# A change to a kernel

A Trainium2 kernel in Tile. Each change is traced through the code before it is run; then its result is given, and at the end why.

## The inputs

From the reference program:

~~~python
D_MODEL = 1024
BATCH = 1
SEQ = 1024
DEPTH = 1
PLE_DIM = 256
D_MIX = D_MODEL
RET_HEADS = 4
RET_HEAD_DIM = 128
RET_WIDTH = RET_HEADS * RET_HEAD_DIM
RET_CHUNK = 128
MLA_HEADS = 8
MLA_NOPE_DIM = 64
MLA_ROPE_DIM = 32
MLA_QK_DIM = MLA_NOPE_DIM + MLA_ROPE_DIM
MLA_V_DIM = 64
MLA_WIDTH = MLA_HEADS * MLA_V_DIM
MLA_Q_LORA = 384
MLA_KV_LORA = 256
Q_BLOCK = 128
IN_COLS = 4 * RET_WIDTH + MLA_Q_LORA + MLA_KV_LORA + MLA_ROPE_DIM
D_FF = ((8 * D_MODEL // 3 + 255) // 256) * 256
ROPE_BASE = 10000.0
EPS = 1e-6
kernel_name = "hybrid_retention_mla_parallel_heads"
_drawn_inputs = setup_inputs
def setup_inputs(seed: int = 0) -> dict:
    key = jax.random.key(seed)
    ks = jax.random.split(key, 24)
    L = DEPTH
    def nrm(k, shape, fan_in):
        return jax.random.normal(k, shape, jnp.float32) * (fan_in ** -0.5)
    def gain(k, shape):
        return 1.0 + 0.05 * jax.random.normal(k, shape, jnp.float32)
    return {
        "x": jax.random.normal(ks[0], (BATCH, SEQ, D_MODEL), jnp.float32),
        "p": jax.random.normal(ks[1], (DEPTH, BATCH, SEQ, PLE_DIM), jnp.float32),
        "positions": jnp.broadcast_to(jnp.arange(SEQ, dtype=jnp.int32)[None], (BATCH, SEQ)),
        "pre_mix_norm": gain(ks[2], (L, D_MODEL)),
        "w_in": nrm(ks[3], (L, D_MODEL, IN_COLS), D_MODEL),
        "ret_gn_w": gain(ks[4], (L, RET_WIDTH)),
        "mla_q_norm": gain(ks[5], (L, MLA_Q_LORA)),
        "w_uq": nrm(ks[6], (L, MLA_Q_LORA, MLA_HEADS * MLA_QK_DIM), MLA_Q_LORA),
        "mla_kv_norm": gain(ks[7], (L, MLA_KV_LORA)),
        "w_ukv": nrm(ks[8], (L, MLA_KV_LORA, MLA_HEADS * (MLA_NOPE_DIM + MLA_V_DIM)), MLA_KV_LORA),
        "w_o": nrm(ks[9], (L, D_MIX, D_MODEL), D_MIX),
        "post_mix_norm": gain(ks[10], (L, D_MODEL)),
        "pre_ffn_norm": gain(ks[11], (L, D_MODEL)),
        "w_gate": nrm(ks[12], (L, D_MODEL, D_FF), D_MODEL),
        "w_up": nrm(ks[13], (L, D_MODEL, D_FF), D_MODEL),
        "w_down": nrm(ks[14], (L, D_FF, D_MODEL), D_FF),
        "post_ffn_norm": gain(ks[15], (L, D_MODEL)),
        "w_ple_proj": nrm(ks[16], (L, PLE_DIM, D_MODEL), PLE_DIM),
        "ple_norm": gain(ks[17], (L, D_MODEL)),
        "w_ple_gate": nrm(ks[18], (L, D_MODEL, D_MODEL), D_MODEL),
        "b_ple_gate": 0.02 * jax.random.normal(ks[19], (L, D_MODEL), jnp.float32),
    }
def setup_inputs(seed=0):
    import zlib
    import numpy as np
    out = dict(_drawn_inputs(seed))
    spreads = {}
    factors = {'mla_q_norm': 6.877,
     'mla_kv_norm': 4.89,
     'ple_norm': 3.624,
     'b_ple_gate': 8.0,
     'ret_gn_w': 8.0}
    for name, (base, spread) in spreads.items():
        noise = np.random.default_rng([zlib.crc32(name.encode()), seed]).standard_normal(out[name].shape)
        drawn = base * np.exp(spread * noise) if base else spread * noise
        out[name] = __import__('jax').numpy.asarray(drawn.astype(out[name].dtype))
    for name, factor in factors.items():
        out[name] = (out[name] * factor).astype(out[name].dtype)
    return out
~~~

## The kernel

This version passes the check below. Parts that the changes do not touch are left out, as marked.

~~~python
import math
from contextlib import ExitStack
import numpy as np
import concourse.bass as bass
import concourse.tile as tile
from concourse import mybir
from concourse._compat import with_exitstack
F32 = mybir.dt.float32
F32R = mybir.dt.float32r
I32 = mybir.dt.int32
AF = mybir.ActivationFunctionType
ALU = mybir.AluOpType
PSUM = bass.MemoryType.PSUM
DRAM = bass.MemoryType.DRAM
P = 128
S = 1024
D = 1024
NT = S // P
EPS = 1e-6
RH, RD = 4, 128
NH, NOPE, ROPE, VD = 8, 64, 32, 64
QK = NOPE + ROPE
QL, KVL = 384, 256
AW = QL + KVL + ROPE
AC = AW // 2
DFF = 2816
NF = DFF // P
GRP = 2
PLE = 256
SC = 1.0 / math.sqrt(QK)
def _f32(v):
    return float(np.float32(v))
def _pieces(v, bits, n):
    out = []
    for _ in range(n - 1):
        e = math.floor(math.log2(abs(v)))
        q = 2.0 ** (e - bits + 1)
        out.append(math.floor(v / q) * q)
        v -= out[-1]
    return out + [_f32(v)]
TWO_PI = _pieces(2.0 * math.pi, 11, 3)
MAGIC = 1.5 * 2.0**23
MAGIC_HI = MAGIC * 4096.0
PI_LO = float(np.nextafter(np.float32(math.pi), np.float32(0)))
@with_exitstack
def hybrid_layer(ctx: ExitStack, tc: tile.TileContext, a: dict, out: bass.AP):
    nc = tc.nc
    act, dve, pool, pe, sp = nc.scalar, nc.vector, nc.gpsimd, nc.tensor, nc.sync
    const = ctx.enter_context(tc.tile_pool(name="const", bufs=1))
    big = ctx.enter_context(tc.tile_pool(name="big", bufs=1))
    small = ctx.enter_context(tc.tile_pool(name="small", bufs=4))
    dram = ctx.enter_context(tc.tile_pool(name="dram", bufs=1, space=DRAM))
    ps = ctx.enter_context(tc.tile_pool(name="ps", bufs=2, space=PSUM))
    def ps2(name):
        return ps.tile([P, 2 * 512], F32, tag="s", name=name)
    def ps1(name, tag="t"):
        return ps.tile([P, 512], F32, tag=tag, name=name)
    def split(hi, lo, src, scale=None):
        if scale is None:
            act.copy(out=hi, in_=src)
            dve.tensor_tensor(out=lo, in0=src, in1=hi.bitcast(F32), op=ALU.subtract)
        else:
            act.activation(hi, src, AF.Copy, scale=scale)
            dve.scalar_tensor_tensor(
                out=lo, in0=src, scalar=scale, in1=hi.bitcast(F32), op0=ALU.mult, op1=ALU.subtract
            )
    def products(dst, terms):
        n = 3 * len(terms)
        m = 0
        for wh, wl, xh, xl in terms:
            for l, r in ((wh, xh), (wh, xl), (wl, xh)):
                pe.matmul(dst, l, r, start=(m == 0), stop=(m == n - 1))
                m += 1
    def slot(ring, src, n=S, name="w"):
        raw = raws.tile([P, S], F32, tag="raw", name=f"raw_{name}")[:, :n]
        sp.dma_start(out=raw, in_=src)
        hi = ring.tile([P, S], F32R, tag="whi", name=f"hi_{name}")[:, :n]
        lo = ring.tile([P, S], F32R, tag="wlo", name=f"lo_{name}")[:, :n]
        split(hi, lo, raw)
        return hi, lo
    def ring(stack, name, n):
        return scoped(stack, name, n)
    def scoped(stack, name, bufs=1):
        return stack.enter_context(tc.tile_pool(name=name, bufs=bufs, reuse_waits="tile"))
    def cload(src, shape, name, dt=F32):
        t = const.tile(shape, dt, name=name)
        sp.dma_start(out=t, in_=src)
        return t
    def rsqrt(dst, src, scale):
        dve.tensor_scalar(out=dst, in0=src, scalar1=scale, scalar2=EPS, op0=ALU.mult, op1=ALU.add)
        n = dst.shape[-1]
        pool.tensor_tensor(out=dst, in0=dst, in1=mhalf[:, :n], op=ALU.pow)
    def bcast(stack_pool, src, name):
        t = stack_pool.tile([P, D], F32, name=name, bufs=1)
        sp.dma_start(out=t, in_=src.broadcast_to([P, D]))
        return t
    ident = cload(a["ident"], [P, P], "ident")
    mhalf = const.tile([P, 32], F32, name="mhalf")
    pool.memset(mhalf, -0.5)
    bh = big.tile([P, 8, S], F32R, name="bh")
    bl = big.tile([P, 8, S], F32R, name="bl")
    kd = [dram.tile([NH * NOPE, S], F32, name=f"kd{i}") for i in range(2)]
    qd = [dram.tile([NH * NOPE, S], F32, name=f"qd{i}") for i in range(2)]
    qrd = [dram.tile([NH * ROPE, S], F32, name=f"qrd{i}") for i in range(2)]
    krd = [dram.tile([ROPE, S], F32, name=f"krd{i}") for i in range(2)]
    vd = dram.tile([NH, P, NT, 2 * VD], F32, name="vd")
    md = dram.tile([RH, P, S], F32, name="md")
    hd = dram.tile([S, D], F32, name="hd")
    ed = dram.tile([S, D], F32, name="ed")
    raws = scoped(ctx, "raws", 3)
    stk = ExitStack()
    tabs = scoped(stk, "tabs")
    tcos, tsin, ang = [tabs.tile([P, S], F32, name=n) for n in ("tcos", "tsin", "ang")]
    st_a = ExitStack()
    r1 = ring(st_a, "r1", 4)
    tb = scoped(st_a, "tb")
    pw = scoped(st_a, "pw")
    st_c = ExitStack()
    pa = scoped(st_c, "pa")
    wpre = bcast(pa, a["w_pre"], "wpre")
    cq = pa.tile([P, NT, AW], F32, name="cq")
    wah = pw.tile([P, 8, AW], F32R, tag="hi", name="wah")
    wal = pw.tile([P, 8, AW], F32R, tag="lo", name="wal")
    def to_features(src, t):
        ts = slice(t * P, (t + 1) * P)
        for c in range(2):
            pt = ps1("ptf")
            for i in range(4):
                k = 4 * c + i
                pe.transpose(pt[:, i * P : (i + 1) * P], src[:, k * P : (k + 1) * P], ident)
            v = pt.rearrange("p (k n) -> p k n", k=4)
            split(bh[:, 4 * c : 4 * c + 4, ts], bl[:, 4 * c : 4 * c + 4, ts], v)
    def norm_in(t):
        ts = slice(t * P, (t + 1) * P)
        xt = pa.tile([P, D], F32, name="xt", bufs=2)
        sp.dma_start(out=xt, in_=a["x"][ts])
        ss = small.tile([P, 1], F32, name="ss")
        act.activation(bl[:, :, ts], xt.rearrange("p (k n) -> p k n", k=8), AF.Square, accum_out=ss)
        rsqrt(ss, ss, 1.0 / D)
        dve.scalar_tensor_tensor(out=xt, in0=xt, scalar=ss, in1=wpre, op0=ALU.mult, op1=ALU.mult)
        to_features(xt, t)
    norm_in(0)
    for k in range(8):
        rawa = raws.tile([P, S], F32, tag="raw", name=f"ra{k}")[:, :AW]
        sp.dma_start(out=rawa, in_=a["w_a"][k])
        split(wah[:, k, :], wal[:, k, :], rawa)
    def rotary(ang, kh, kl):
        dve.tensor_scalar(out=kh, in0=ang, scalar1=_f32(0.5 / math.pi), scalar2=MAGIC_HI, op0=ALU.mult, op1=ALU.add)
        dve.tensor_scalar(out=kh, in0=kh, scalar1=-MAGIC_HI, scalar2=None, op0=ALU.add)
        dve.scalar_tensor_tensor(out=kl, in0=ang, scalar=_f32(0.5 / math.pi), in1=kh, op0=ALU.mult, op1=ALU.subtract)
        dve.tensor_scalar(out=kl, in0=kl, scalar1=MAGIC, scalar2=None, op0=ALU.add)
        dve.tensor_scalar(out=kl, in0=kl, scalar1=-MAGIC, scalar2=None, op0=ALU.add)
        for c in TWO_PI:
            for k in (kh, kl):
                dve.scalar_tensor_tensor(out=ang, in0=k, scalar=-c, in1=ang, op0=ALU.mult, op1=ALU.add)
        dve.tensor_scalar(out=ang, in0=ang, scalar1=PI_LO, scalar2=-PI_LO, op0=ALU.min, op1=ALU.max)
        act.activation(kh, ang, AF.Sin)
        dve.scalar_tensor_tensor(out=ang, in0=ang, scalar=-1.0, in1=ang, op0=ALU.mult, op1=ALU.min)
        dve.tensor_scalar(out=ang, in0=ang, scalar1=_f32(math.pi / 2), scalar2=None, op0=ALU.add)
        act.activation(kl, ang, AF.Sin)
    for t in range(NT):
        if t:
            norm_in(t)
        pt = ps2(f"pa{t}")
        ca, cb = pt[:, 0:AC], pt[:, 512 : 512 + AC]
        for c, dst in ((0, ca), (1, cb)):
            products(
                dst,
                [
                    (bh[:, k, t * P : (t + 1) * P], bl[:, k, t * P : (t + 1) * P],
                     wah[:, k, c * AC : (c + 1) * AC], wal[:, k, c * AC : (c + 1) * AC])
# ... lines 172 to 174 left out
        sst = small.tile([P, 3], F32, name="sst")
        dst = cq[:, t, :]
# ... lines 177 to 181 left out
        fac = small.tile([P, 2], F32, name="fac")
# ... lines 183 to 187 left out
        act.copy(out=dst[:, QL + KVL :], in_=cb[:, QL - AC + KVL : AC])
    RA, HR = RD // 2, ROPE // 2
    invr = cload(a["inv_r"], [P, 1], "invr")
    posb = raws.tile([P, S], I32, tag="raw", name="posb")
    sp.dma_start(out=posb, in_=a["pos_row"].broadcast_to([P, S]))
    dve.tensor_scalar(out=ang, in0=posb, scalar1=invr, scalar2=None, op0=ALU.mult)
    rotary(ang, tsin, tcos)
    dve.tensor_scalar(out=tsin[RA:], in0=tsin[RA:], scalar1=-1.0, scalar2=None, op0=ALU.mult)
    posi = tb.tile([P, NT], I32, name="posi")
    sp.dma_start(out=posi, in_=a["pos"])
    inv = tb.tile([P, HR], F32, name="inv")
    sp.dma_start(out=inv, in_=a["inv_m"].broadcast_to([P, HR]))
    posf = tb.tile([P, NT], F32, name="posf")
    dve.tensor_copy(out=posf, in_=posi)
    angm, sin, cos = [tb.tile([P, NT, HR], F32, name=n) for n in ("angm", "msin", "mcos")]
# ... lines 203 to 209 left out
    mc = tb.tile([P, NT, ROPE], F32, name="mc")
    ms = tb.tile([P, NT, ROPE], F32, name="ms")
# ... lines 212 to 215 left out
    kr = tb.tile([P, NT, ROPE], F32, name="kr")
    kr2 = tb.tile([P, NT, ROPE], F32, name="kr2")
# ... lines 218 to 224 left out
    cth = pw.tile([P, 8, AW], F32R, tag="hi", name="cth").rearrange("p a b -> p (a b)")[:, : 5 * S].rearrange(
        "p (b n) -> p b n", b=5)
    ctl = pw.tile([P, 8, AW], F32R, tag="lo", name="ctl").rearrange("p a b -> p (a b)")[:, : 5 * S].rearrange(
        "p (b n) -> p b n", b=5)
    for hf in range(2):
        for b in (3, 4, 0, 1, 2):
# ... lines 231 to 235 left out
            split(cth[:, b, cs], ctl[:, b, cs], pt, w)
    st_c.close()
    pq = scoped(st_a, "pq")
    def stage(name):
        return (pq.tile([P, S], F32R, name="sth", bufs=2), pq.tile([P, S], F32R, name="stl", bufs=2))
    def store(dst, hl, rows):
        for d, s in zip(dst, hl):
            sp.dma_start(out=d, in_=s[:rows].bitcast(F32))
    hl = stage("kr")
    pt = ps2("pkr")
# ... lines 246 to 249 left out
    wkvs = [slot(r1, a["w_ukv"][k], name=f"kv{k}") for k in range(2)]
    for j in range(NH // 2):
        pt = ps2(f"pk{j}")
        for hf in range(2):
            cs = slice(hf * 512, (hf + 1) * 512)
            products(pt[:, cs], [(wkvs[k][0][:, j * P : (j + 1) * P], wkvs[k][1][:, j * P : (j + 1) * P],
                                  cth[:, 3 + k, cs], ctl[:, 3 + k, cs]) for k in range(2)])
# ... lines 257 to 259 left out
    for t in range(NT):
        pt = ps1("pv", "o")
        ts = slice(t * P, (t + 1) * P)
        products(pt, [(cth[:, 3 + k, ts], ctl[:, 3 + k, ts], wkvs[k][0][:, 512:], wkvs[k][1][:, 512:]) for k in range(2)])
        vs = pq.tile([P, NH, 2 * VD], F32R, name="vs", bufs=2)
        split(vs[:, :, :VD], vs[:, :, VD:], pt.rearrange("p (h d) -> p h d", h=NH))
        sp.dma_start(out=vd[:, :, t, :].rearrange("h p d -> p h d"), in_=vs.bitcast(F32))
    wqs = [slot(r1, a["w_uq"][k], 768, name=f"q{k}") for k in range(3)]
    for j in range(NH // 2):
        pt = ps2(f"pq{j}")
        for hf in range(2):
            cs = slice(hf * 512, (hf + 1) * 512)
            products(pt[:, cs], [(wqs[k][0][:, j * P : (j + 1) * P], wqs[k][1][:, j * P : (j + 1) * P],
                                  cth[:, k, cs], ctl[:, k, cs]) for k in range(3)])
# ... lines 274 to 276 left out
    qr = pq.tile([P, NT, NH * ROPE], F32, name="qr")
    for u in range(NT // 2):
        pt = ps1("pqr", "o")
        for i in range(2):
            t = 2 * u + i
            ts = slice(t * P, (t + 1) * P)
            products(pt[:, i * 256 : (i + 1) * 256],
                     [(cth[:, k, ts], ctl[:, k, ts], wqs[k][0][:, 512:], wqs[k][1][:, 512:]) for k in range(3)])
        q2 = pq.tile([P, 2, NH * ROPE], F32, name="q2", bufs=2)
# ... lines 286 to 298 left out
        pt = ps2("pqt")
# ... lines 300 to 304 left out
    r1 = ring(stk, "r1b", 9)
    pr = scoped(stk, "pr", 2)
# ... lines 307 to 309 left out
    dmask = pr.tile([P, RH, P], F32, name="dmask", bufs=1)
    sp.dma_start(out=dmask, in_=a["dmask"])
    g_ret = [1.0 - 2.0 ** (-5.0 - h) for h in range(RH)]
    for j in range(RH // 2):
        wv = [slot(r1, a["w_ret"][j, 0, c], name=f"v{j}{c}") for c in range(2)]
        vt = pr.tile([P, NT, 2 * RD], F32, name="vt", bufs=1)
# ... lines 316 to 327 left out
        wk = [[slot(r1, a["w_ret"][j, n, c], name=f"r{j}{n}{c}") for c in range(2)] for n in (1, 2, 3)]
        for hh in range(2):
            h = 2 * j + hh
            def proj(n, hf, name):
                pt = ps1(name)
                cs = slice(hf * 512, (hf + 1) * 512)
                products(pt, [(wk[n][k // 4][0][:, (k % 4) * 256 + hh * P : (k % 4) * 256 + (hh + 1) * P],
                               wk[n][k // 4][1][:, (k % 4) * 256 + hh * P : (k % 4) * 256 + (hh + 1) * P],
                               bh[:, k, cs], bl[:, k, cs]) for k in range(8)])
                return pt
            rprev = None
            for hf in range(2):
                cs = slice(hf * 512, (hf + 1) * 512)
                qk = []
                for n, nm in ((0, "q"), (1, "k")):
                    pt = proj(n, hf, f"p{nm}{h}{hf}")
                    o = pr.tile([P, 512], F32, name=f"{nm}T")
                    t2 = pr.tile([P, 512], F32, name="rt")
# ... lines 346 to 352 left out
                sg = pr.tile([P, 512], F32, name="sg")
# ... lines 354 to 358 left out
                sT = pr.tile([P, 4, P], F32, name="sT")
# ... lines 360 to 365 left out
                kz = pr.tile([P, 512], F32, name="kz")
# ... lines 367 to 372 left out
                for c in range(4):
# ... lines 374 to 376 left out
                    rn = pr.tile([P, P], F32, name="rn", bufs=10)
# ... lines 378 to 390 left out
                st = small.tile([P, 4, 6], F32, name="gst")
                mv = small.tile([P, 4, 2], F32, name="gmv")
# ... lines 393 to 397 left out
                f = small.tile([P, 4], F32, name="gf")
# ... lines 399 to 402 left out
                gn = pr.tile([P, 512], F32, name="gn")
# ... lines 404 to 413 left out
    for h in range(RH):
        raw = raws.tile([P, S], F32, tag="raw", name=f"mr{h}")
        sp.dma_start(out=raw, in_=md[h])
        split(bh[:, h, :], bl[:, h, :], raw)
    stk.close()
    st2 = ExitStack()
    pm = scoped(st2, "pm", 2)
    r2 = ring(st2, "r2", 2)
    cmask = pm.tile([P, S], F32, name="cmask", bufs=1)
    sp.dma_start(out=cmask, in_=a["cmask"])
    for h in range(NH):
        qk = []
        for nope, rope, nm in ((qd, qrd, "q"), (kd, krd, "k")):
            for i in range(2):
                t = pm.tile([P, S], F32R, name=f"{nm}{i}")
                sp.dma_start(out=t[:NOPE].bitcast(F32), in_=nope[i][h * NOPE : (h + 1) * NOPE])
                sp.dma_start(out=t[NOPE:QK].bitcast(F32),
                             in_=rope[i][h * ROPE : (h + 1) * ROPE] if nm == "q" else rope[i])
                qk.append(t[:QK])
        qh, ql, kh_, kl_ = qk
        vt = pm.tile([P, NT, 2 * VD], F32R, name="vt2")
        sp.dma_start(out=vt.bitcast(F32), in_=vd[h])
        for gg in range(2):
            po = ps1("po", "o")
            for g in (2 * gg, 2 * gg + 1):
                pb = []
                for i in (2 * g, 2 * g + 1):
                    n = (i + 1) * P
                    c1 = slice(i * P, (i + 1) * P)
# ... lines 443 to 450 left out
                    nm = small.tile([P, 1], F32, name="nm")
# ... lines 452 to 454 left out
                    pr_ = pm.tile([P, S], F32, name="pr", bufs=4)
                    rs = small.tile([P, 1], F32, name="rs")
                    act.activation(pr_[:, :n].rearrange("p (c n) -> p c n", c=nc_), sv, AF.Exp, bias=nm, scale=-1.0,
                                   accum_out=rs)
                    ri = small.tile([P, 1], F32, name="ri")
# ... lines 460 to 463 left out
                for jj in range(g + 1):
# ... lines 465 to 471 left out
                    th = pm.tile([P, 512], F32R, name="th", bufs=4)[:, :nn]
                    tl = pm.tile([P, 512], F32R, name="tl", bufs=4)[:, :nn]
# ... lines 474 to 482 left out
            cs = slice(gg * 512, (gg + 1) * 512)
            ot = pm.tile([P, 512], F32, name="ot")
            act.copy(out=ot[:64], in_=po[64:])
            os_ = pm.tile([P, 512], F32, name="os")
            rows = slice((h % 2) * 64, (h % 2) * 64 + 64)
            dve.tensor_tensor(out=os_[rows], in0=po[:64], in1=ot[:64], op=ALU.add)
            split(bh[rows, 4 + h // 2, cs], bl[rows, 4 + h // 2, cs], os_[rows])
    wple = bcast(pm, a["w_plen"], "wple")
    wp = [slot(r2, a["w_pp"][k], name=f"pp{k}") for k in range(2)]
    pth = [pm.tile([P, S], F32R, name=f"pth{k}", bufs=1) for k in range(2)]
    ptl = [pm.tile([P, S], F32R, name=f"ptl{k}", bufs=1) for k in range(2)]
    for k in range(2):
        raw = raws.tile([P, S], F32, tag="raw", name=f"rp{k}")
        sp.dma_start(out=raw, in_=a["pT"][k])
        split(pth[k], ptl[k], raw)
    for t in range(NT):
        ts = slice(t * P, (t + 1) * P)
        pt = ps2("ple")
        for c in range(2):
            cs = slice(c * 512, (c + 1) * 512)
            products(pt[:, cs], [(pth[k][:, ts], ptl[k][:, ts], wp[k][0][:, cs], wp[k][1][:, cs]) for k in range(2)])
        es = pm.tile([P, D], F32, name="es")
        ss = small.tile([P, 1], F32, name="ess")
        act.activation(es, pt, AF.Square, accum_out=ss)
        rsqrt(ss, ss, 1.0 / D)
        es2 = pm.tile([P, D], F32, name="es")
        dve.scalar_tensor_tensor(out=es2, in0=pt, scalar=ss, in1=wple, op0=ALU.mult, op1=ALU.mult)
        sp.dma_start(out=ed[ts], in_=es2)
    st2.close()
    st3 = ExitStack()
    r3 = ring(st3, "r3", 8)
    p3 = scoped(st3, "p3", 2)
    wpm = bcast(p3, a["w_post"], "wpm")
    wpf = bcast(p3, a["w_pref"], "wpf")
    wo = [slot(r3, a["w_o"][k], name=f"o{k}") for k in range(8)]
    for t in range(NT):
        ts = slice(t * P, (t + 1) * P)
        xt = p3.tile([P, D], F32, name="xt3")
        sp.dma_start(out=xt, in_=a["x"][ts])
        pt = ps2("po3")
        for c in range(2):
            cs = slice(c * 512, (c + 1) * 512)
            products(pt[:, cs], [(bh[:, k, ts], bl[:, k, ts], wo[k][0][:, cs], wo[k][1][:, cs]) for k in range(8)])
        ht = p3.tile([P, D], F32, name="ht")
        ss = small.tile([P, 1], F32, name="s3")
        act.activation(ht, pt, AF.Square, accum_out=ss)
        rsqrt(ss, ss, 1.0 / D)
        ht = p3.tile([P, D], F32, name="ht")
        dve.scalar_tensor_tensor(out=ht, in0=pt, scalar=ss, in1=wpm, op0=ALU.mult, op1=ALU.mult)
        dve.tensor_tensor(out=ht, in0=ht, in1=xt, op=ALU.add)
        sp.dma_start(out=hd[ts], in_=ht)
        hn = p3.tile([P, D], F32, name="hn")
        ss = small.tile([P, 1], F32, name="s3")
        act.activation(hn, ht, AF.Square, accum_out=ss)
        rsqrt(ss, ss, 1.0 / D)
        hn = p3.tile([P, D], F32, name="hn")
# ... lines 539 to 541 left out
    st5 = ExitStack()
    pacc = scoped(st5, "pacc")
    acc = [pacc.tile([P, D], F32, name=f"acc{t}") for t in range(NT)]
    st4 = ExitStack()
    r4 = ring(st4, "r4", 7)
    p4 = scoped(st4, "p4", 1)
    groups = [list(range(i, min(i + GRP, NF))) for i in range(0, NF, GRP)]
    def gate_up(f):
        w = [slot(r4, a[n][f], name=f"{n}{f}") for n in ("w_gate", "w_up")]
        pts = []
        for (wh, wl) in w:
            pt = ps2("gu")
            for hf in range(2):
                cs = slice(hf * 512, (hf + 1) * 512)
                products(pt[:, cs], [(wh[:, k * P : (k + 1) * P], wl[:, k * P : (k + 1) * P], bh[:, k, cs], bl[:, k, cs])
                                     for k in range(8)])
            pts.append(pt)
            if len(pts) == 1:
                sg = p4.tile([P, S], F32, name="sg4", bufs=2)
                act.activation(sg, pt, AF.Silu)
        dve.tensor_tensor(out=sg, in0=pts[1], in1=sg, op=ALU.mult)
        ah = p4.tile([P, S], F32R, name="ah", bufs=GRP + 1)
        al = p4.tile([P, S], F32R, name="al", bufs=GRP + 1)
        split(ah, al, sg)
        return ah, al
    def down(gi, aa):
        wd = [slot(r4, a["w_down"][f], name=f"d{f}") for f in groups[gi]]
        for t in range(NT):
            ts = slice(t * P, (t + 1) * P)
            for c in range(2):
                cs = slice(c * 512, (c + 1) * 512)
                pt = ps1("pd", "o")
                products(pt, [(ah[:, ts], al[:, ts], wd[i][0][:, cs], wd[i][1][:, cs]) for i, (ah, al) in enumerate(aa)])
                if gi == 0:
                    act.copy(out=acc[t][:, cs], in_=pt)
                else:
                    dve.tensor_tensor(out=acc[t][:, cs], in0=pt, in1=acc[t][:, cs], op=ALU.add)
    pend = None
    for gi, fs in enumerate(groups):
# ... lines 581 to 588 left out
    r5 = ring(st5, "r5", 8)
    p5 = scoped(st5, "p5", 2)
    wpo = bcast(p5, a["w_postf"], "wpo")
    bg = bcast(p5, a["b_pg"], "bg")
    wg = [slot(r5, a["w_pg"][k], name=f"pg{k}") for k in range(8)]
    for t in range(NT):
        ts = slice(t * P, (t + 1) * P)
        h1 = p5.tile([P, D], F32, name="h1")
        sp.dma_start(out=h1, in_=hd[ts])
        z = p5.tile([P, D], F32, name="z")
        ss = small.tile([P, 1], F32, name="s5")
        act.activation(z, acc[t], AF.Square, accum_out=ss)
        rsqrt(ss, ss, 1.0 / D)
        dve.scalar_tensor_tensor(out=acc[t], in0=acc[t], scalar=ss, in1=wpo, op0=ALU.mult, op1=ALU.mult)
        dve.tensor_tensor(out=acc[t], in0=acc[t], in1=h1, op=ALU.add)
        to_features(acc[t], t)
    for t in range(NT):
        ts = slice(t * P, (t + 1) * P)
        et = p5.tile([P, D], F32, name="h1")
        sp.dma_start(out=et, in_=ed[ts])
        pt = ps2("pg")
# ... lines 610 to 612 left out
        z = p5.tile([P, D], F32, name="z")
        dve.tensor_tensor(out=z, in0=pt, in1=bg, op=ALU.add)
        act.activation(z, z, AF.Sigmoid)
        pool.tensor_tensor(out=z, in0=z, in1=et, op=ALU.mult)
        dve.tensor_tensor(out=z, in0=z, in1=acc[t], op=ALU.add)
        sp.dma_start(out=out[ts], in_=z)
    st5.close()
def _constants():
    f = np.float32
    inv = [(f(1.0) / np.power(f(10000.0), np.arange(n, dtype=f) / f(n))).astype(f) for n in (RD // 2, ROPE // 2)]
    lg = np.log(f(1.0) - np.power(f(2.0), f(-5.0) - np.arange(RH, dtype=f)).astype(f)).astype(f)
    j = np.arange(P, dtype=f)
    dec = np.exp(-(j[:, None, None] + 1) * lg[None, :, None].astype(np.float64)) * RD**-0.5
    dmask = np.where(j[None, None, :] >= j[:, None, None], dec, 0.0).astype(f)
    zeta = (np.exp((P - 1 - j)[:, None] * lg[None, :].astype(np.float64)) * RD**-0.5).astype(f)
    xi = np.exp((j + 1)[:, None] * lg[None, :]).astype(f)
    cmask = np.zeros((P, S), f)
    cmask[:, S - P :] = np.where(j[None, :] <= j[:, None], 0.0, -1e30)
    return {
        "inv_r": np.concatenate([inv[0], inv[0]])[:, None], "inv_m": inv[1][None], "dmask": dmask, "zeta": zeta, "xi": xi, "cmask": cmask,
        "ident": np.eye(P, dtype=f),
    }
def _layout(i):
    c = np.ascontiguousarray
    x = i["x"][0]
    w_in = i["w_in"][0]
    rw = RH * RD
    ret = np.stack([w_in[:, n * rw : (n + 1) * rw] for n in (2, 0, 1, 3)])
    ret = ret.reshape(4, 2, 4, P, 2, 2 * RD).transpose(4, 0, 1, 3, 2, 5).reshape(2, 4, 2, P, S)
    uq = i["w_uq"][0].reshape(3, P, NH, QK)
    uq = np.concatenate([uq[..., :NOPE].reshape(3, P, -1), uq[..., NOPE:].reshape(3, P, -1)], -1)
    ukv = i["w_ukv"][0].reshape(2, P, NH, NOPE + VD)
    ukv = np.concatenate([ukv[..., :NOPE].reshape(2, P, -1), ukv[..., NOPE:].reshape(2, P, -1)], -1)
    def cols(v, n):
        return c(v.reshape(n, P).T)
    def ff(w):
        return c(w.reshape(8, P, NF, P).transpose(2, 1, 0, 3).reshape(NF, P, S))
    return {
# ... lines 651 to 654 left out
        "w_a": c(w_in[:, 4 * rw :]).reshape(8, P, AW), "w_ret": c(ret), "w_uq": c(uq), "w_ukv": c(ukv),
# ... lines 656 to 660 left out
def kernel(**inputs):
# ... lines 662 to 666 left out
    for name, v in host.items():
        arrays[f"in_{name}"] = v
        args[name] = nc.dram_tensor(f"in_{name}", v.shape, mybir.dt.from_np(v.dtype), kind="ExternalInput").ap()
    out = nc.dram_tensor("out_0", (S, D), F32, kind="ExternalOutput").ap()
# ... lines 671 to 675 left out
~~~

## The check

Each version is built for the chip and then run in the instruction-level simulator with its race detector on. The run must end, and the outputs must be finite and agree with the reference within bounds. A version can fail by a data race, a semaphore race, a deadlock, NaN or inf, wrong values, a read of memory that it has not written, or a refusal by the build. The simulator fills memory that was never written with NaN and refuses most reads of bytes that still belong to an earlier tile. Tile gives a tile its slot at its first write; tiles of one tag take their slots in the order in which the code first writes them, while other ready work may be reordered; a deadlock over slots is found when the kernel is built.

## Change 1, to the kernel above

~~~diff
--- before.py
+++ after.py
@@ -26,6 +26,8 @@
 DFF = 2816
 NF = DFF // P
 GRP = 2
+NSLOT = 8
+AB = 3
 PLE = 256
 SC = 1.0 / math.sqrt(QK)
 def _f32(v):
@@ -51,10 +53,11 @@
     small = ctx.enter_context(tc.tile_pool(name="small", bufs=4))
     dram = ctx.enter_context(tc.tile_pool(name="dram", bufs=1, space=DRAM))
     ps = ctx.enter_context(tc.tile_pool(name="ps", bufs=2, space=PSUM))
+    psf = ctx.enter_context(tc.tile_pool(name="psf", bufs=1, space=PSUM))
     def ps2(name):
         return ps.tile([P, 2 * 512], F32, tag="s", name=name)
     def ps1(name, tag="t"):
-        return ps.tile([P, 512], F32, tag=tag, name=name)
+        return (ps if tag == "t" else psf).tile([P, 512], F32, tag=tag, name=name)
     def split(hi, lo, src, scale=None):
         if scale is None:
             act.copy(out=hi, in_=src)
@@ -71,15 +74,14 @@
             for l, r in ((wh, xh), (wh, xl), (wl, xh)):
                 pe.matmul(dst, l, r, start=(m == 0), stop=(m == n - 1))
                 m += 1
-    def slot(ring, src, n=S, name="w"):
+    def pair(name):
+        return (ring.tile([P, S], F32R, tag="hi", name=f"hi_{name}"), ring.tile([P, S], F32R, tag="lo", name=f"lo_{name}"))
+    def slot(src, n=S, name="w"):
         raw = raws.tile([P, S], F32, tag="raw", name=f"raw_{name}")[:, :n]
-        sp.dma_start(out=raw, in_=src)
-        hi = ring.tile([P, S], F32R, tag="whi", name=f"hi_{name}")[:, :n]
-        lo = ring.tile([P, S], F32R, tag="wlo", name=f"lo_{name}")[:, :n]
-        split(hi, lo, raw)
-        return hi, lo
-    def ring(stack, name, n):
-        return scoped(stack, name, n)
+        sp.dma_start(out=raw if len(src.shape) == 2 else raw.rearrange("p (b n) -> p b n", b=src.shape[1]), in_=src)
+        hi, lo = pair(name)
+        split(hi[:, :n], lo[:, :n], raw)
+        return hi[:, :n], lo[:, :n]
     def scoped(stack, name, bufs=1):
         return stack.enter_context(tc.tile_pool(name=name, bufs=bufs, reuse_waits="tile"))
     def cload(src, shape, name, dt=F32):
@@ -107,20 +109,18 @@
     md = dram.tile([RH, P, S], F32, name="md")
     hd = dram.tile([S, D], F32, name="hd")
     ed = dram.tile([S, D], F32, name="ed")
+    od = dram.tile([S, D], F32, name="od")
     raws = scoped(ctx, "raws", 3)
+    ring = scoped(ctx, "ring", NSLOT)
     stk = ExitStack()
     tabs = scoped(stk, "tabs")
-    tcos, tsin, ang = [tabs.tile([P, S], F32, name=n) for n in ("tcos", "tsin", "ang")]
+    tcos, tsin = [tabs.tile([P, S], F32, name=n) for n in ("tcos", "tsin")]
     st_a = ExitStack()
-    r1 = ring(st_a, "r1", 4)
     tb = scoped(st_a, "tb")
-    pw = scoped(st_a, "pw")
     st_c = ExitStack()
     pa = scoped(st_c, "pa")
     wpre = bcast(pa, a["w_pre"], "wpre")
     cq = pa.tile([P, NT, AW], F32, name="cq")
-    wah = pw.tile([P, 8, AW], F32R, tag="hi", name="wah")
-    wal = pw.tile([P, 8, AW], F32R, tag="lo", name="wal")
     def to_features(src, t):
         ts = slice(t * P, (t + 1) * P)
         for c in range(2):
@@ -140,10 +140,10 @@
         dve.scalar_tensor_tensor(out=xt, in0=xt, scalar=ss, in1=wpre, op0=ALU.mult, op1=ALU.mult)
         to_features(xt, t)
     norm_in(0)
-    for k in range(8):
-        rawa = raws.tile([P, S], F32, tag="raw", name=f"ra{k}")[:, :AW]
-        sp.dma_start(out=rawa, in_=a["w_a"][k])
-        split(wah[:, k, :], wal[:, k, :], rawa)
+    wa = [slot(a["w_a"][i : min(i + AB, 16)].rearrange("b p n -> p b n"), AC * min(AB, 16 - i), name=f"a{i}") for i in range(0, 16, AB)]
+    def wa_of(n, k, c):
+        i = 2 * k + c
+        return wa[i // AB][n][:, (i % AB) * AC : (i % AB + 1) * AC]
     def rotary(ang, kh, kl):
         dve.tensor_scalar(out=kh, in0=ang, scalar1=_f32(0.5 / math.pi), scalar2=MAGIC_HI, op0=ALU.mult, op1=ALU.add)
         dve.tensor_scalar(out=kh, in0=kh, scalar1=-MAGIC_HI, scalar2=None, op0=ALU.add)
@@ -167,8 +167,7 @@
             products(
                 dst,
                 [
-                    (bh[:, k, t * P : (t + 1) * P], bl[:, k, t * P : (t + 1) * P],
-                     wah[:, k, c * AC : (c + 1) * AC], wal[:, k, c * AC : (c + 1) * AC])
+                    (bh[:, k, t * P : (t + 1) * P], bl[:, k, t * P : (t + 1) * P], wa_of(0, k, c), wa_of(1, k, c))
                     for k in range(8)
                 ],
             )
@@ -188,11 +187,20 @@
         act.copy(out=dst[:, QL + KVL :], in_=cb[:, QL - AC + KVL : AC])
     RA, HR = RD // 2, ROPE // 2
     invr = cload(a["inv_r"], [P, 1], "invr")
-    posb = raws.tile([P, S], I32, tag="raw", name="posb")
-    sp.dma_start(out=posb, in_=a["pos_row"].broadcast_to([P, S]))
+    H2 = S // 2
+    posb = pa.tile([P, H2], I32, name="posb")
+    for i in range(2):
+        sp.dma_start(out=posb[i * RA : (i + 1) * RA], in_=a["pos_row"][:, i * H2 : (i + 1) * H2].broadcast_to([RA, H2]))
+    ang, rsin, rcos = [pa.tile([P, H2], F32, name=n) for n in ("ang", "rsin", "rcos")]
     dve.tensor_scalar(out=ang, in0=posb, scalar1=invr, scalar2=None, op0=ALU.mult)
-    rotary(ang, tsin, tcos)
-    dve.tensor_scalar(out=tsin[RA:], in0=tsin[RA:], scalar1=-1.0, scalar2=None, op0=ALU.mult)
+    rotary(ang, rsin, rcos)
+    nsin = ang
+    dve.tensor_scalar(out=nsin, in0=rsin, scalar1=-1.0, scalar2=None, op0=ALU.mult)
+    for i in range(2):
+        hs, cs = slice(i * RA, (i + 1) * RA), slice(i * H2, (i + 1) * H2)
+        for dst, top, bot in ((tcos, rcos, rcos), (tsin, rsin, nsin)):
+            sp.dma_start(out=dst[:RA, cs], in_=top[hs])
+            sp.dma_start(out=dst[RA:, cs], in_=bot[hs])
     posi = tb.tile([P, NT], I32, name="posi")
     sp.dma_start(out=posi, in_=a["pos"])
     inv = tb.tile([P, HR], F32, name="inv")
@@ -222,10 +230,8 @@
     dve.tensor_tensor(out=kr, in0=kr, in1=kr2, op=ALU.add)
     wq = cload(a["w_qn"], [P, 3], "wq")
     wkv = cload(a["w_kvn"], [P, 2], "wkv")
-    cth = pw.tile([P, 8, AW], F32R, tag="hi", name="cth").rearrange("p a b -> p (a b)")[:, : 5 * S].rearrange(
-        "p (b n) -> p b n", b=5)
-    ctl = pw.tile([P, 8, AW], F32R, tag="lo", name="ctl").rearrange("p a b -> p (a b)")[:, : 5 * S].rearrange(
-        "p (b n) -> p b n", b=5)
+    wkvs = [slot(a["w_ukv"][k], name=f"kv{k}") for k in range(2)]
+    ct = {b: pair(f"ct{b}") for b in (3, 4, 0, 1, 2)}
     for hf in range(2):
         for b in (3, 4, 0, 1, 2):
             pt = ps1("pct")
@@ -233,7 +239,7 @@
                 pe.transpose(pt[:, i * P : (i + 1) * P], cq[:, hf * 4 + i, b * P : (b + 1) * P], ident)
             w = wq[:, b : b + 1] if b < 3 else wkv[:, b - 3 : b - 2]
             cs = slice(hf * 512, (hf + 1) * 512)
-            split(cth[:, b, cs], ctl[:, b, cs], pt, w)
+            split(ct[b][0][:, cs], ct[b][1][:, cs], pt, w)
     st_c.close()
     pq = scoped(st_a, "pq")
     def stage(name):
@@ -247,30 +253,29 @@
         pe.transpose(pt[:ROPE, t * P : (t + 1) * P], kr[:, t, :], ident)
     split(hl[0][:ROPE], hl[1][:ROPE], pt[:ROPE])
     store([krd[0], krd[1]], hl, ROPE)
-    wkvs = [slot(r1, a["w_ukv"][k], name=f"kv{k}") for k in range(2)]
     for j in range(NH // 2):
         pt = ps2(f"pk{j}")
         for hf in range(2):
             cs = slice(hf * 512, (hf + 1) * 512)
             products(pt[:, cs], [(wkvs[k][0][:, j * P : (j + 1) * P], wkvs[k][1][:, j * P : (j + 1) * P],
-                                  cth[:, 3 + k, cs], ctl[:, 3 + k, cs]) for k in range(2)])
+                                  ct[3 + k][0][:, cs], ct[3 + k][1][:, cs]) for k in range(2)])
         hl = stage("k")
         split(hl[0], hl[1], pt)
         store([kd[i][j * P : (j + 1) * P] for i in range(2)], hl, P)
     for t in range(NT):
         pt = ps1("pv", "o")
         ts = slice(t * P, (t + 1) * P)
-        products(pt, [(cth[:, 3 + k, ts], ctl[:, 3 + k, ts], wkvs[k][0][:, 512:], wkvs[k][1][:, 512:]) for k in range(2)])
+        products(pt, [(ct[3 + k][0][:, ts], ct[3 + k][1][:, ts], wkvs[k][0][:, 512:], wkvs[k][1][:, 512:]) for k in range(2)])
         vs = pq.tile([P, NH, 2 * VD], F32R, name="vs", bufs=2)
         split(vs[:, :, :VD], vs[:, :, VD:], pt.rearrange("p (h d) -> p h d", h=NH))
         sp.dma_start(out=vd[:, :, t, :].rearrange("h p d -> p h d"), in_=vs.bitcast(F32))
-    wqs = [slot(r1, a["w_uq"][k], 768, name=f"q{k}") for k in range(3)]
+    wqs = [slot(a["w_uq"][k], 768, name=f"q{k}") for k in range(3)]
     for j in range(NH // 2):
         pt = ps2(f"pq{j}")
         for hf in range(2):
             cs = slice(hf * 512, (hf + 1) * 512)
             products(pt[:, cs], [(wqs[k][0][:, j * P : (j + 1) * P], wqs[k][1][:, j * P : (j + 1) * P],
-                                  cth[:, k, cs], ctl[:, k, cs]) for k in range(3)])
+                                  ct[k][0][:, cs], ct[k][1][:, cs]) for k in range(3)])
         hl = stage("q")
         split(hl[0], hl[1], pt, SC)
         store([qd[i][j * P : (j + 1) * P] for i in range(2)], hl, P)
@@ -281,7 +286,7 @@
             t = 2 * u + i
             ts = slice(t * P, (t + 1) * P)
             products(pt[:, i * 256 : (i + 1) * 256],
-                     [(cth[:, k, ts], ctl[:, k, ts], wqs[k][0][:, 512:], wqs[k][1][:, 512:]) for k in range(3)])
+                     [(ct[k][0][:, ts], ct[k][1][:, ts], wqs[k][0][:, 512:], wqs[k][1][:, 512:]) for k in range(3)])
         q2 = pq.tile([P, 2, NH * ROPE], F32, name="q2", bufs=2)
         for i in range(2):
             t = 2 * u + i
@@ -302,7 +307,6 @@
         split(hl[0], hl[1], pt, SC)
         store([qrd[i][b * P : (b + 1) * P] for i in range(2)], hl, P)
     st_a.close()
-    r1 = ring(stk, "r1b", 9)
     pr = scoped(stk, "pr", 2)
     gnw = cload(a["w_gn"], [P, RH], "gnw")
     xi = cload(a["xi"], [P, RH], "xi")
@@ -311,7 +315,7 @@
     sp.dma_start(out=dmask, in_=a["dmask"])
     g_ret = [1.0 - 2.0 ** (-5.0 - h) for h in range(RH)]
     for j in range(RH // 2):
-        wv = [slot(r1, a["w_ret"][j, 0, c], name=f"v{j}{c}") for c in range(2)]
+        wv = [slot(a["w_ret"][j, 0, c], name=f"v{j}{c}") for c in range(2)]
         vt = pr.tile([P, NT, 2 * RD], F32, name="vt", bufs=1)
         for u in range(NT // 2):
             pt = ps1("prv", "o")
@@ -325,7 +329,7 @@
             for i in range(2):
                 t = 2 * u + i
                 act.copy(out=vt[:, t, :], in_=pt[:, i * 256 : (i + 1) * 256])
-        wk = [[slot(r1, a["w_ret"][j, n, c], name=f"r{j}{n}{c}") for c in range(2)] for n in (1, 2, 3)]
+        wk = [[slot(a["w_ret"][j, n, c], name=f"r{j}{n}{c}") for c in range(2)] for n in (1, 2, 3)]
         for hh in range(2):
             h = 2 * j + hh
             def proj(n, hf, name):
@@ -418,28 +422,26 @@
     stk.close()
     st2 = ExitStack()
     pm = scoped(st2, "pm", 2)
-    r2 = ring(st2, "r2", 2)
     cmask = pm.tile([P, S], F32, name="cmask", bufs=1)
     sp.dma_start(out=cmask, in_=a["cmask"])
+    def operand(nope, rope, n, h, cs, nm):
+        t = pm.tile([P, n], F32R, name=nm)
+        sp.dma_start(out=t[:NOPE].bitcast(F32), in_=nope[h * NOPE : (h + 1) * NOPE, cs])
+        sp.dma_start(out=t[NOPE:QK].bitcast(F32), in_=rope[:, cs])
+        return t[:QK]
     for h in range(NH):
-        qk = []
-        for nope, rope, nm in ((qd, qrd, "q"), (kd, krd, "k")):
-            for i in range(2):
-                t = pm.tile([P, S], F32R, name=f"{nm}{i}")
-                sp.dma_start(out=t[:NOPE].bitcast(F32), in_=nope[i][h * NOPE : (h + 1) * NOPE])
-                sp.dma_start(out=t[NOPE:QK].bitcast(F32),
-                             in_=rope[i][h * ROPE : (h + 1) * ROPE] if nm == "q" else rope[i])
-                qk.append(t[:QK])
-        qh, ql, kh_, kl_ = qk
+        kh_, kl_ = [operand(kd[i], krd[i], S, h, slice(0, S), f"k{i}") for i in range(2)]
         vt = pm.tile([P, NT, 2 * VD], F32R, name="vt2")
         sp.dma_start(out=vt.bitcast(F32), in_=vd[h])
         for gg in range(2):
+            cs = slice(gg * 512, (gg + 1) * 512)
+            qh, ql = [operand(qd[i], qrd[i][h * ROPE : (h + 1) * ROPE], 512, h, cs, f"q{i}") for i in range(2)]
             po = ps1("po", "o")
             for g in (2 * gg, 2 * gg + 1):
                 pb = []
                 for i in (2 * g, 2 * g + 1):
                     n = (i + 1) * P
-                    c1 = slice(i * P, (i + 1) * P)
+                    c1 = slice((i % 4) * P, (i % 4 + 1) * P)
                     sc = ps2("sc")
                     nc_ = 1 if n <= 512 else 2
                     w = max(n // nc_, 256)
@@ -452,7 +454,7 @@
                     dve.tensor_tensor_reduce(
                         out=sv, in0=sv, in1=cmask[:, S - n :].rearrange("p (c n) -> p c n", c=nc_),
                         scale=-1.0, scalar=3.0e38, op0=ALU.add, op1=ALU.min, accum_out=nm)
-                    pr_ = pm.tile([P, S], F32, name="pr", bufs=4)
+                    pr_ = pm.tile([P, S], F32, name="pr", bufs=3)
                     rs = small.tile([P, 1], F32, name="rs")
                     act.activation(pr_[:, :n].rearrange("p (c n) -> p c n", c=nc_), sv, AF.Exp, bias=nm, scale=-1.0,
                                    accum_out=rs)
@@ -469,8 +471,8 @@
                     for m, (kk, qq) in enumerate(blk):
                         pe.transpose(pt[:, m * P : (m + 1) * P], pb[qq][:, kk * P : (kk + 1) * P], ident)
                     nn = len(blk) * P
-                    th = pm.tile([P, 512], F32R, name="th", bufs=4)[:, :nn]
-                    tl = pm.tile([P, 512], F32R, name="tl", bufs=4)[:, :nn]
+                    th = pm.tile([P, 512], F32R, name="th", bufs=3)[:, :nn]
+                    tl = pm.tile([P, 512], F32R, name="tl", bufs=3)[:, :nn]
                     split(th, tl, pt[:, :nn])
                     off = (g % 2) * 256
                     for kk in (2 * jj, 2 * jj + 1):
@@ -480,62 +482,55 @@
                             src, dst = slice(256, 384), slice(off + 128, off + 256)
                         pe.matmul(po[:, dst], vt[:, kk, :], th[:, src], start=(kk == 0), stop=False)
                         pe.matmul(po[:, dst], vt[:, kk, :], tl[:, src], start=False, stop=(kk == last))
-            cs = slice(gg * 512, (gg + 1) * 512)
-            ot = pm.tile([P, 512], F32, name="ot")
-            act.copy(out=ot[:64], in_=po[64:])
             os_ = pm.tile([P, 512], F32, name="os")
             rows = slice((h % 2) * 64, (h % 2) * 64 + 64)
-            dve.tensor_tensor(out=os_[rows], in0=po[:64], in1=ot[:64], op=ALU.add)
+            act.copy(out=os_[rows], in_=po[64:])
+            dve.tensor_tensor(out=os_[rows], in0=po[:64], in1=os_[rows], op=ALU.add)
             split(bh[rows, 4 + h // 2, cs], bl[rows, 4 + h // 2, cs], os_[rows])
-    wple = bcast(pm, a["w_plen"], "wple")
-    wp = [slot(r2, a["w_pp"][k], name=f"pp{k}") for k in range(2)]
-    pth = [pm.tile([P, S], F32R, name=f"pth{k}", bufs=1) for k in range(2)]
-    ptl = [pm.tile([P, S], F32R, name=f"ptl{k}", bufs=1) for k in range(2)]
-    for k in range(2):
-        raw = raws.tile([P, S], F32, tag="raw", name=f"rp{k}")
-        sp.dma_start(out=raw, in_=a["pT"][k])
-        split(pth[k], ptl[k], raw)
-    for t in range(NT):
-        ts = slice(t * P, (t + 1) * P)
-        pt = ps2("ple")
-        for c in range(2):
-            cs = slice(c * 512, (c + 1) * 512)
-            products(pt[:, cs], [(pth[k][:, ts], ptl[k][:, ts], wp[k][0][:, cs], wp[k][1][:, cs]) for k in range(2)])
-        es = pm.tile([P, D], F32, name="es")
-        ss = small.tile([P, 1], F32, name="ess")
-        act.activation(es, pt, AF.Square, accum_out=ss)
-        rsqrt(ss, ss, 1.0 / D)
-        es2 = pm.tile([P, D], F32, name="es")
-        dve.scalar_tensor_tensor(out=es2, in0=pt, scalar=ss, in1=wple, op0=ALU.mult, op1=ALU.mult)
-        sp.dma_start(out=ed[ts], in_=es2)
+    def product_to(dst, lhs, rhs, copy):
+        for t in range(NT):
+            ts = slice(t * P, (t + 1) * P)
+            e = raws.tile([P, S], F32, tag="raw", name="fill")
+            for c in range(2):
+                cs = slice(c * 512, (c + 1) * 512)
+                pt = ps1("fill", "f")
+                products(pt, [(l[0][:, ts], l[1][:, ts], r[0][:, cs], r[1][:, cs]) for l, r in zip(lhs, rhs)])
+                copy(out=e[:, cs], in_=pt)
+            sp.dma_start(out=dst[ts], in_=e)
+    wo = [slot(a["w_o"][k], name=f"o{k}") for k in range(4)]
+    product_to(od, [(bh[:, k, :], bl[:, k, :]) for k in range(4)], wo, dve.tensor_copy)
+    wp = [slot(a["w_pp"][k], name=f"pp{k}") for k in range(2)]
+    pt_ = [slot(a["pT"][k], name=f"pt{k}") for k in range(2)]
+    product_to(ed, pt_, wp, act.copy)
     st2.close()
     st3 = ExitStack()
-    r3 = ring(st3, "r3", 8)
     p3 = scoped(st3, "p3", 2)
     wpm = bcast(p3, a["w_post"], "wpm")
     wpf = bcast(p3, a["w_pref"], "wpf")
-    wo = [slot(r3, a["w_o"][k], name=f"o{k}") for k in range(8)]
+    wo = [slot(a["w_o"][k], name=f"o{k}") for k in range(4, 8)]
     for t in range(NT):
         ts = slice(t * P, (t + 1) * P)
         xt = p3.tile([P, D], F32, name="xt3")
         sp.dma_start(out=xt, in_=a["x"][ts])
+        part = p3.tile([P, D], F32, name="part")
+        sp.dma_start(out=part, in_=od[ts])
         pt = ps2("po3")
         for c in range(2):
             cs = slice(c * 512, (c + 1) * 512)
-            products(pt[:, cs], [(bh[:, k, ts], bl[:, k, ts], wo[k][0][:, cs], wo[k][1][:, cs]) for k in range(8)])
+            products(pt[:, cs], [(bh[:, k + 4, ts], bl[:, k + 4, ts], wo[k][0][:, cs], wo[k][1][:, cs]) for k in range(4)])
+        dve.tensor_tensor(out=part, in0=pt, in1=part, op=ALU.add)
         ht = p3.tile([P, D], F32, name="ht")
         ss = small.tile([P, 1], F32, name="s3")
-        act.activation(ht, pt, AF.Square, accum_out=ss)
+        act.activation(ht, part, AF.Square, accum_out=ss)
         rsqrt(ss, ss, 1.0 / D)
         ht = p3.tile([P, D], F32, name="ht")
-        dve.scalar_tensor_tensor(out=ht, in0=pt, scalar=ss, in1=wpm, op0=ALU.mult, op1=ALU.mult)
-        dve.tensor_tensor(out=ht, in0=ht, in1=xt, op=ALU.add)
+        dve.scalar_tensor_tensor(out=ht, in0=part, scalar=ss, in1=wpm, op0=ALU.mult, op1=ALU.mult)
+        pool.tensor_tensor(out=ht, in0=ht, in1=xt, op=ALU.add)
         sp.dma_start(out=hd[ts], in_=ht)
         hn = p3.tile([P, D], F32, name="hn")
         ss = small.tile([P, 1], F32, name="s3")
         act.activation(hn, ht, AF.Square, accum_out=ss)
         rsqrt(ss, ss, 1.0 / D)
-        hn = p3.tile([P, D], F32, name="hn")
         dve.scalar_tensor_tensor(out=hn, in0=ht, scalar=ss, in1=wpf, op0=ALU.mult, op1=ALU.mult)
         to_features(hn, t)
     st3.close()
@@ -543,11 +538,10 @@
     pacc = scoped(st5, "pacc")
     acc = [pacc.tile([P, D], F32, name=f"acc{t}") for t in range(NT)]
     st4 = ExitStack()
-    r4 = ring(st4, "r4", 7)
     p4 = scoped(st4, "p4", 1)
     groups = [list(range(i, min(i + GRP, NF))) for i in range(0, NF, GRP)]
     def gate_up(f):
-        w = [slot(r4, a[n][f], name=f"{n}{f}") for n in ("w_gate", "w_up")]
+        w = [slot(a[n][f], name=f"{n}{f}") for n in ("w_gate", "w_up")]
         pts = []
         for (wh, wl) in w:
             pt = ps2("gu")
@@ -557,7 +551,7 @@
                                      for k in range(8)])
             pts.append(pt)
             if len(pts) == 1:
-                sg = p4.tile([P, S], F32, name="sg4", bufs=2)
+                sg = p4.tile([P, S], F32, name="sg4", bufs=1)
                 act.activation(sg, pt, AF.Silu)
         dve.tensor_tensor(out=sg, in0=pts[1], in1=sg, op=ALU.mult)
         ah = p4.tile([P, S], F32R, name="ah", bufs=GRP + 1)
@@ -565,12 +559,12 @@
         split(ah, al, sg)
         return ah, al
     def down(gi, aa):
-        wd = [slot(r4, a["w_down"][f], name=f"d{f}") for f in groups[gi]]
+        wd = [slot(a["w_down"][f], name=f"d{f}") for f in groups[gi]]
         for t in range(NT):
             ts = slice(t * P, (t + 1) * P)
             for c in range(2):
                 cs = slice(c * 512, (c + 1) * 512)
-                pt = ps1("pd", "o")
+                pt = ps1("pd")
                 products(pt, [(ah[:, ts], al[:, ts], wd[i][0][:, cs], wd[i][1][:, cs]) for i, (ah, al) in enumerate(aa)])
                 if gi == 0:
                     act.copy(out=acc[t][:, cs], in_=pt)
@@ -586,11 +580,11 @@
         pend = (gi, aa)
     down(*pend)
     st4.close()
-    r5 = ring(st5, "r5", 8)
     p5 = scoped(st5, "p5", 2)
     wpo = bcast(p5, a["w_postf"], "wpo")
+    wpl = bcast(p5, a["w_plen"], "wpl")
     bg = bcast(p5, a["b_pg"], "bg")
-    wg = [slot(r5, a["w_pg"][k], name=f"pg{k}") for k in range(8)]
+    wg = [slot(a["w_pg"][k], name=f"pg{k}") for k in range(8)]
     for t in range(NT):
         ts = slice(t * P, (t + 1) * P)
         h1 = p5.tile([P, D], F32, name="h1")
@@ -600,22 +594,29 @@
         act.activation(z, acc[t], AF.Square, accum_out=ss)
         rsqrt(ss, ss, 1.0 / D)
         dve.scalar_tensor_tensor(out=acc[t], in0=acc[t], scalar=ss, in1=wpo, op0=ALU.mult, op1=ALU.mult)
-        dve.tensor_tensor(out=acc[t], in0=acc[t], in1=h1, op=ALU.add)
+        pool.tensor_tensor(out=acc[t], in0=acc[t], in1=h1, op=ALU.add)
         to_features(acc[t], t)
     for t in range(NT):
         ts = slice(t * P, (t + 1) * P)
         et = p5.tile([P, D], F32, name="h1")
         sp.dma_start(out=et, in_=ed[ts])
+        z = p5.tile([P, D], F32, name="z")
+        ss = small.tile([P, 1], F32, name="s6")
+        act.activation(z, et, AF.Square, accum_out=ss)
+        rsqrt(ss, ss, 1.0 / D)
+        dve.scalar_tensor_tensor(out=et, in0=et, scalar=ss, in1=wpl, op0=ALU.mult, op1=ALU.mult)
         pt = ps2("pg")
         for c in range(2):
             cs = slice(c * 512, (c + 1) * 512)
             products(pt[:, cs], [(bh[:, k, ts], bl[:, k, ts], wg[k][0][:, cs], wg[k][1][:, cs]) for k in range(8)])
         z = p5.tile([P, D], F32, name="z")
-        dve.tensor_tensor(out=z, in0=pt, in1=bg, op=ALU.add)
-        act.activation(z, z, AF.Sigmoid)
-        pool.tensor_tensor(out=z, in0=z, in1=et, op=ALU.mult)
-        dve.tensor_tensor(out=z, in0=z, in1=acc[t], op=ALU.add)
-        sp.dma_start(out=out[ts], in_=z)
+        for c in range(2):
+            cs = slice(c * 512, (c + 1) * 512)
+            dve.tensor_tensor(out=z[:, cs], in0=pt[:, cs], in1=bg[:, cs], op=ALU.add)
+            act.activation(z[:, cs], z[:, cs], AF.Sigmoid)
+            dve.tensor_tensor(out=z[:, cs], in0=z[:, cs], in1=et[:, cs], op=ALU.mult)
+            dve.tensor_tensor(out=z[:, cs], in0=z[:, cs], in1=acc[t][:, cs], op=ALU.add)
+            sp.dma_start(out=out[ts, cs], in_=z[:, cs])
     st5.close()
 def _constants():
     f = np.float32
@@ -652,7 +653,7 @@
         "pos_row": c(i["positions"]), "pos": c(i["positions"][0].reshape(NT, P).T),
         "w_pre": c(i["pre_mix_norm"]), "w_gn": cols(i["ret_gn_w"][0], RH),
         "w_qn": cols(i["mla_q_norm"][0], 3), "w_kvn": cols(i["mla_kv_norm"][0], 2),
-        "w_a": c(w_in[:, 4 * rw :]).reshape(8, P, AW), "w_ret": c(ret), "w_uq": c(uq), "w_ukv": c(ukv),
+        "w_a": c(w_in[:, 4 * rw :].reshape(8, P, 2, AC).transpose(0, 2, 1, 3)).reshape(16, P, AC), "w_ret": c(ret), "w_uq": c(uq), "w_ukv": c(ukv),
         "w_o": c(i["w_o"][0]).reshape(8, P, D), "w_post": c(i["post_mix_norm"]), "w_pref": c(i["pre_ffn_norm"]),
         "w_gate": ff(i["w_gate"][0]), "w_up": ff(i["w_up"][0]), "w_down": c(i["w_down"][0]).reshape(NF, P, D),
         "w_postf": c(i["post_ffn_norm"]), "w_pp": c(i["w_ple_proj"][0]).reshape(2, P, D),
~~~

### Trace

1. The diff, in order.
   - Constants: `NSLOT = 8`, `AB = 3`.
   - PSUM: new pool `psf` (bufs=1); `ps1` sends tags other than "t" there.
   - `slot` and `pair` now use one `ring` pool, tags "hi" and "lo", 8 slots each.
   - New DRAM tile `od`. `w_a` becomes 16 blocks of [P, 336], loaded three at a time.
   - Rotary tables are built on [P, 512] and spread by DMA.
   - `cth`/`ctl` become five ring pairs `ct`.
   - Retention takes its slots from `ring`.
   - Attention: `operand`, 512-column q tiles, `c1` modulo 4, fewer buffers, no `ot`.
   - `product_to` writes `od` and the raw PLE product `ed`. The post-mix sum adds `part`.
   - FFN: `sg4` bufs=1, `pd` on tag "t". The tail normalises `et` and works by halves.
   - `_layout` re-blocks `w_a`.

2. PSUM space. `ps` tag "s" takes 2 slots × 2 banks = 4, tag "t" takes 2, and `psf` tags "o" and "f" take 1 each. The total is 8 of 8 banks, so it fits.

3. Could single-slot tag "o" block itself? `pv`, `pqr` and `prv` each make one tile per trip, read out before the next. `po` lives through one `gg`, and its last readers are `act.copy` and the `tensor_tensor` with `po[:64]`. The fill loop holds one "f" tile at a time. Whether the left-out retention lines hold two "o" tiles at once cannot be seen; the printed lines show no such pair. `pd` on "t" is one bank, copied or added at once.

4. Projection blocks. `range(0, 16, 3)` gives 0, 3, 6, 9, 12, 15: six slots. Width is 3 × 336 = 1008 ≤ 1024; the last is 1 × 336. For k=0, c=0, index 0 is in slot 0 at column 0. For k=4, c=1, index 9 is in slot 3 at column 0. For k=7, c=1, index 15 is in slot 5 at column 0. On the host, `reshape(8, P, 2, AC).transpose(0, 2, 1, 3)` puts block 2k+c at feature block k, half c. The DMA destination `p (b n) -> p b n` with b=3 (or 1) matches the source [P, b, 336]. Values agree.

5. Ring order, first phase. `wa` holds 6 and `kv0`, `kv1` make 8. `ct3` is first written after the last projection read `wa`, so five `ct` pairs take freed slots. Creation and first-write order both run 3, 4, 0, 1, 2. Live now: 2 + 5 = 7. `q0` takes the eighth; `q1` and `q2` need two of the slots of `kv0`, `kv1`, `ct3` and `ct4`, last read in the `pv` loop, which precedes them and needs no q. No cycle.

6. Ring order, later. Retention j=0: `wv` 2 + `wk` 6 = 8. For j=1, `wv` reuses the old `wv` slots, and `wk` waits for j=0's heads, which need nothing newer. Then `wo` 0–3, `wp` 2, `pt_` 2 = 8. `wo` 4–7 need the first four, whose last reader is the `od` product. A gate/up pair is consumed within `gate_up`, and `down` holds 2. The loop around them is partly left out, but both functions finish reading their slots before returning. `wg` takes 8 at the end, with no other slot wanted while they live.

7. The raw tag. `product_to` draws `fill` tiles from the same three slots as weight loads. Could a fill hold a slot that its own operands need? The four `wo` raws come first and are released by `split`. Each `e` is then written and stored by DMA. The `wp` and `pt_` raws follow. Every waiter depends on earlier entries only. `e` is written in both halves before its store.

8. Rotary spread. Partitions 0–63 of `posb` hold positions 0–511 and 64–127 hold 512–1023; `invr` repeats its 64 frequencies. For i=1, `hs` is 64:128 and `cs` is 512:1024, so `tcos` gets `rcos[64:]` in both row halves, and `tsin` gets `rsin` on top and `nsin` below: the old sign change. `nsin = ang` overwrites `ang` only after `rotary`; Tile orders that write behind the ScalarE read. Eight DMAs fill all four quarters of both tables before retention reads. `pa` closes afterwards, and its releases depend on every accessor, these DMAs included.

9. Attention indices. For gg=0, i is 0–3 and `c1` covers 0–511. For gg=1, i is 4–7 and i%4 is 0–3 again, with q loaded from columns 512–1023. Rows 0–63 come from `nope` and 64–95 from `rope`, then `t[:QK]` is used, so no unwritten byte is read. `cs` is now set before the inner loops; no printed inner line rebinds it, though some inner lines are left out. `pb` holds two `pr_` tiles at a time, fewer than 3.

10. The new add. `act.copy(out=os_[rows], in_=po[64:])` writes exactly the rows that the add reads. For odd h, `in0` is PSUM at partition 0 and `in1` is SBUF at 64. The Trainium skill's Vector page gives the compiler's mismatch refusal and the hang for two SBUF inputs; here there is one. The PSUM page allows one PSUM tensor input, and there is one. The in-place output coincides exactly with `in1`.

11. SBUF in attention, the tight phase. `big` 65536 + `raws` 12288 + `ring` 65536 = 143360. `pm`: cmask 4096, k 16384, q 8192, vt2 8192, pr 12288, th+tl 12288, os 4096 = 65536. Total 208896, before `const` and `small`. The old phase was 65536 + 12288 + r2 16384 + pm 114688 (cmask 4096, q/k 32768, vt2 8192, pr 16384, th+tl 16384, ot+os 8192, wple 4096, pth/ptl 16384, es 8192) = 208896, the same. `small` trades "ess" for "s6". Usable is about 212992, and `const` is unchanged. The printed `const` and `small` tiles come to about 2.6 KB, against 4096 left. FFN is 143360 + 32768 + 28672 = 204800; the tail also has 61440 beyond 143360. The first phase drops both 21 KiB weight tiles and stays lower. Space closes.

12. Post-mix. `od` covers k 0–3 over all rows and `po3` adds k 4–7; the sum is the old one regrouped. `to_features(hn, t)` overwrites `bh`/`bl` columns that the `od` product read; Tile tracks that write after read. The missing second `hn` only makes VectorE overwrite the Square scratch after ScalarE.

13. Tail. `ed` now holds the raw product, and `et` is scaled by its rsqrt and `wpl` before use: the former arithmetic moved. Each `z` half is fully written before its DMA. Pool adds take `ht`, `xt`, `acc` and `h1`, all SBUF, so the no-PSUM rule for that engine holds.

14. Weighing: no printed line yields a fault. The riskiest new access is the five `ct` pairs in slots of the shared ring, closed by the order in step 5. The remaining doubt is the hidden use of tag "o" and the narrow space. A pass is forecast.

Verdict before the run: it passes the check (chance of passing: 86 in 100).

### Result

The version passed the check.

## Why change 1 passed

A near version was refused by the build:

~~~text
ValueError: Not enough space for pool "p5" with 36 kb per partition, max_allocated=0 in MemoryType.SB. There was 33.28125 kb per partition left
  Pool allocated at kernel.py:86
  line 673, in kernel: hybrid_layer(tc, args, out)
~~~

From that version to this one:

~~~diff
--- before.py
+++ after.py
@@ -599,5 +599,5 @@
     for t in range(NT):
         ts = slice(t * P, (t + 1) * P)
-        et = p5.tile([P, D], F32, name="et")
+        et = p5.tile([P, D], F32, name="h1")
         sp.dma_start(out=et, in_=ed[ts])
         z = p5.tile([P, D], F32, name="z")
~~~

The place where space broke in the near version is the tail; by step 11's sums the attention phase is tighter still (208896 bytes against 204800). `pacc` stays open with eight `acc` tiles while `p5` opens with two slots per tag (one for each broadcast, which sets `bufs=1`), and the change adds `wpl` beside `wpo` and `bg`.

The near version named the PLE tile `et`. A tile's default tag is its name, so that opened a third double-buffered tag: 3 × 4 KiB for the broadcasts plus `h1`, `z` and `et` at 8 KiB each gives 36 KiB, the figure in the message. Only 33.28125 KiB were left.

In the passing version `et = p5.tile([P, D], F32, name="h1")` shares the two `h1` slots: 12 + 8 + 8 = 28 KiB, with 5.28125 KiB to spare. Sharing is sound. Each `h1` tile of the first loop is last read by `pool.tensor_tensor(out=acc[t], in0=acc[t], in1=h1, op=ALU.add)`, which needs nothing from the second loop.

The sharing rule is Tile's, applied to names in the code; the limit comes from the message. That line already stood in the earlier kernel, whose `p5` had no `wpl`.

The trace in hindsight. The forecast was right. Step 11 decides the tail: "the tail also has 61440 beyond 143360" is `pacc` 32768 plus `p5` 28672, and 28672 bytes is the 28 KiB that fits. The step does not break `p5` down by tag or say that `et` borrows `h1`.

Recounted, its attention sums (65536 for `pm`, 208896 in all) and FFN sum (204800) hold, as do the eight PSUM banks, the six `wa` slots and the eight rotary DMAs.

Steps 3, 6 and 9 rested partly on left-out lines, and step 11 on an estimate for `const` and `small`. The result settles for this check the hidden use of tag "o", the ring order and the space. It settles nothing about the chip, where the version was not run.

To carry over. When a change adds a tile to a pool that opens beside long-lived tiles, add up that pool by tag times `bufs`, and check which tiles share a tag through their name: here one name was worth 8 KiB.
